# Two-lane scheduling of the recurrent back half, a one-shot reload of the spilled activation quarter, and longer delays before several stores

A Trainium2 kernel in Tile, reviewed for correctness before it was run.

## The reference

~~~python
import jax, jax.numpy as jnp
from jax import lax
import numpy as np
D_MODEL = 1024
BATCH = 1
SEQ = 1024
DEPTH = 1
DEC_BATCH = 8
DEC_SEQ = 1
PAST_LEN = 2048
PAGE_SIZE = 128
D_RNN = D_MODEL
N_RNN_BLOCKS = 16
RNN_BLOCK = D_RNN // N_RNN_BLOCKS
CONV_WIDTH = 4
LRU_C = 8.0
HEAD_DIM = 64
H_G = 8
ATTN_GROUPS = ((128, 1), (512, 4), (2048, 16))
N_GROUPS = 3
D_ATTN = H_G * HEAD_DIM
Q_BLOCK = 128
ALIBI_MAX = 8.0
EPS = 1e-6
NEG_INF = -1e30
SPLIT_SIZES = (D_RNN, D_RNN, N_GROUPS * D_ATTN, N_GROUPS * D_ATTN, N_GROUPS * D_ATTN, D_ATTN, D_MODEL, D_MODEL)
D_IN = 2 * D_RNN + 3 * N_GROUPS * D_ATTN + D_ATTN + 2 * D_MODEL
kernel_name = "hawk_dilated_alibi_hybrid_step"
def split_points():
    pts, acc = [], 0
    for s in SPLIT_SIZES[:-1]:
        acc += s
        pts.append(acc)
    return pts
def rms_norm(x, gain):
    x32 = x.astype(jnp.float32)
    y = x32 * lax.rsqrt(jnp.mean(x32 * x32, axis=-1, keepdims=True) + EPS)
    return (y * gain.astype(jnp.float32)).astype(x.dtype)
def alibi_slopes():
    n = N_GROUPS * H_G
    s = 2.0 ** (-ALIBI_MAX * jnp.arange(1, n + 1, dtype=jnp.float32) / n)
    return s.reshape(N_GROUPS, H_G)
def causal_conv(u, buf, conv_w, conv_b):
    T = u.shape[1]
    ext = jnp.concatenate([buf.astype(u.dtype), u], axis=1)
    out = conv_b
    for tap in range(CONV_WIDTH):
        out = out + ext[:, tap:tap + T] * conv_w[tap]
    return out, ext[:, -(CONV_WIDTH - 1):]
def rg_lru(xc, h0, w_a, b_a, w_x, b_x, lam):
    B, T, C = xc.shape
    xb = xc.reshape(B, T, N_RNN_BLOCKS, RNN_BLOCK)
    r = jax.nn.sigmoid((jnp.einsum('btnc,ncd->btnd', xb, w_a).reshape(B, T, C) + b_a).astype(jnp.float32))
    i = jax.nn.sigmoid((jnp.einsum('btnc,ncd->btnd', xb, w_x).reshape(B, T, C) + b_x).astype(jnp.float32))
    log_a = -LRU_C * r * jax.nn.softplus(-lam.astype(jnp.float32))
    a = jnp.exp(log_a)
    b = jnp.sqrt(-jnp.expm1(2.0 * log_a)) * i * xc.astype(jnp.float32)
    b = b.at[:, 0].add(a[:, 0] * h0.astype(jnp.float32))
    def combine(left, right):
        a_l, b_l = left
        a_r, b_r = right
        return a_l * a_r, a_r * b_l + b_r
    _, h = lax.associative_scan(combine, (a, b), axis=1)
    return h.astype(xc.dtype), h[:, -1].astype(h0.dtype)
def dilated_attention_prompt(q, k, v, window, dilation, slopes):
    B, S, H, E = q.shape
    L = S // dilation
    nb = -(-L // Q_BLOCK)
    Lp = nb * Q_BLOCK
    max_steps = window // dilation
    def to_blocks(t):
        t = t.reshape(B, L, dilation, H, E).transpose(0, 2, 1, 3, 4)
        t = jnp.pad(t, ((0, 0), (0, 0), (0, Lp - L), (0, 0), (0, 0)))
        return t.reshape(B, dilation, nb, Q_BLOCK, H, E)
    def with_prev(t):
        prev = jnp.pad(t, ((0, 0), (0, 0), (1, 0), (0, 0), (0, 0), (0, 0)))[:, :, :-1]
        return jnp.concatenate([prev, t], axis=3)
    qb = to_blocks(q)
    kc = with_prev(to_blocks(k))
    vc = with_prev(to_blocks(v))
    s = jnp.einsum('brnqhe,brnkhe->brnhqk', qb, kc, preferred_element_type=jnp.float32) * (HEAD_DIM ** -0.5)
    qi = jnp.arange(Q_BLOCK)
    kj = jnp.arange(2 * Q_BLOCK)
    steps = Q_BLOCK + qi[:, None] - kj[None, :]
    key_sub = jnp.arange(nb)[:, None] * Q_BLOCK - Q_BLOCK + kj[None, :]
    mask = ((steps >= 0) & (steps <= max_steps))[None] & (key_sub >= 0)[:, None, :]
    bias = -slopes[:, None, None] * (steps * dilation).astype(jnp.float32)[None]
    s = jnp.where(mask[None, None, :, None], s + bias[None, None, None], NEG_INF)
    lse = jax.nn.logsumexp(s, axis=-1)
    p = jnp.exp(s - lse[..., None])
    o = jnp.einsum('brnhqk,brnkhe->brnqhe', p.astype(vc.dtype), vc)
    def from_blocks(t):
        t = t.reshape((B, dilation, Lp) + t.shape[4:])[:, :, :L]
        t = jnp.moveaxis(t, 1, 2)
        return t.reshape((B, S) + t.shape[3:])
    return from_blocks(o), from_blocks(jnp.swapaxes(lse, -1, -2))
def dilated_attention_sample(q, k, v, kv_buf, window, dilation, slopes):
    T = q.shape[1]
    Wb = kv_buf.shape[1]
    k_all = jnp.concatenate([kv_buf[:, :, 0].astype(k.dtype), k], axis=1)
    v_all = jnp.concatenate([kv_buf[:, :, 1].astype(v.dtype), v], axis=1)
    steps = jnp.arange(window // dilation + 1)
    idx = Wb + jnp.arange(T)[:, None] - steps[None, :] * dilation
    valid = idx >= 0
    idx_c = jnp.maximum(idx, 0)
    kg = jnp.take(k_all, idx_c, axis=1)
    vg = jnp.take(v_all, idx_c, axis=1)
    s = jnp.einsum('bthe,btkhe->bhtk', q, kg, preferred_element_type=jnp.float32) * (HEAD_DIM ** -0.5)
    bias = -slopes[:, None, None] * (steps * dilation).astype(jnp.float32)[None, None, :]
    s = jnp.where(valid[None, None], s + bias[None], NEG_INF)
    lse = jax.nn.logsumexp(s, axis=-1)
    p = jnp.exp(s - lse[..., None])
    o = jnp.einsum('bhtk,btkhe->bthe', p.astype(vg.dtype), vg)
    return o, jnp.swapaxes(lse, 1, 2)
def merge_dilations(outs, lses):
    o = jnp.stack(outs)
    w = jax.nn.softmax(jnp.stack(lses), axis=0)
    return jnp.sum(o * w[..., None].astype(o.dtype), axis=0)
def hybrid_layer(x, conv_buf, h0, kv_bufs, norm_pre, norm_post, w_in, conv_w, conv_b,
                 lru_w_a, lru_b_a, lru_w_x, lru_b_x, lru_lambda, w_rnn_out, w_attn_out, w_out):
    B, T, _ = x.shape
    xn = rms_norm(x, norm_pre)
    proj = xn @ w_in
    u, z_rnn, q, k, v, z_attn, g_rnn, g_attn = jnp.split(proj, split_points(), axis=-1)
    uc, conv_new = causal_conv(u, conv_buf, conv_w, conv_b)
    h, h_last = rg_lru(uc, h0, lru_w_a, lru_b_a, lru_w_x, lru_b_x, lru_lambda)
    y_rnn = (h * jax.nn.silu(z_rnn)) @ w_rnn_out
    q = q.reshape(B, T, N_GROUPS, H_G, HEAD_DIM)
    k = k.reshape(B, T, N_GROUPS, H_G, HEAD_DIM)
    v = v.reshape(B, T, N_GROUPS, H_G, HEAD_DIM)
    slopes = alibi_slopes()
    outs, lses, kv_new = [], [], []
    for g, (window, dilation) in enumerate(ATTN_GROUPS):
        if kv_bufs is None:
            o, lse = dilated_attention_prompt(q[:, :, g], k[:, :, g], v[:, :, g], window, dilation, slopes[g])
            keep = min(window, T)
            kv_new.append(jnp.stack([k[:, -keep:, g], v[:, -keep:, g]], axis=2))
        else:
            o, lse = dilated_attention_sample(q[:, :, g], k[:, :, g], v[:, :, g], kv_bufs[g], window, dilation, slopes[g])
            kv_new.append(jnp.stack([k[:, :, g], v[:, :, g]], axis=2))
        outs.append(o)
        lses.append(lse)
    y_attn = merge_dilations(outs, lses).reshape(B, T, D_ATTN)
    y_attn = (y_attn * jax.nn.silu(z_attn)) @ w_attn_out
    mixed = jax.nn.sigmoid(g_rnn) * y_rnn + jax.nn.sigmoid(g_attn) * y_attn
    out = rms_norm(mixed @ w_out, norm_post)
    return x + out, conv_new, h_last, kv_new
def setup_inputs(seed: int = 0) -> dict:
    key = jax.random.key(seed)
    ks = jax.random.split(key, 24)
    f32 = jnp.float32
    nrm = lambda k, shape, scale: jax.random.normal(k, shape, f32) * scale
    a_c = jax.random.uniform(ks[0], (DEPTH, D_RNN), f32, 0.9, 0.999)
    a = a_c ** (1.0 / LRU_C)
    lam = jnp.log(a) - jnp.log1p(-a)
    def kv_cache(k, window):
        return nrm(k, (DEPTH, DEC_BATCH, min(window, PAST_LEN), 2, H_G, HEAD_DIM), 1.0)
    return {
        "x_prompt": nrm(ks[1], (BATCH, SEQ, D_MODEL), 1.0),
        "x_sample": nrm(ks[2], (DEC_BATCH, DEC_SEQ, D_MODEL), 1.0),
        "state_conv": nrm(ks[3], (DEPTH, DEC_BATCH, CONV_WIDTH - 1, D_RNN), 1.0),
        "state_h": nrm(ks[4], (DEPTH, DEC_BATCH, D_RNN), 0.5),
        "cache_kv_w128": kv_cache(ks[5], ATTN_GROUPS[0][0]),
        "cache_kv_w512": kv_cache(ks[6], ATTN_GROUPS[1][0]),
        "cache_kv_w2048": kv_cache(ks[7], ATTN_GROUPS[2][0]),
        "norm_pre": 1.0 + nrm(ks[8], (DEPTH, D_MODEL), 0.05),
        "norm_post": 1.0 + nrm(ks[9], (DEPTH, D_MODEL), 0.05),
        "w_in": nrm(ks[10], (DEPTH, D_MODEL, D_IN), D_MODEL ** -0.5),
        "conv_w": nrm(ks[11], (DEPTH, CONV_WIDTH, D_RNN), CONV_WIDTH ** -0.5),
        "conv_b": nrm(ks[12], (DEPTH, D_RNN), 0.01),
        "lru_w_a": nrm(ks[13], (DEPTH, N_RNN_BLOCKS, RNN_BLOCK, RNN_BLOCK), RNN_BLOCK ** -0.5),
        "lru_b_a": nrm(ks[14], (DEPTH, D_RNN), 0.01),
        "lru_w_x": nrm(ks[15], (DEPTH, N_RNN_BLOCKS, RNN_BLOCK, RNN_BLOCK), RNN_BLOCK ** -0.5),
        "lru_b_x": nrm(ks[16], (DEPTH, D_RNN), 0.01),
        "lru_lambda": lam,
        "w_rnn_out": nrm(ks[17], (DEPTH, D_RNN, D_MODEL), D_RNN ** -0.5),
        "w_attn_out": nrm(ks[18], (DEPTH, D_ATTN, D_MODEL), D_ATTN ** -0.5),
        "w_out": nrm(ks[19], (DEPTH, D_MODEL, D_MODEL), D_MODEL ** -0.5),
    }
def reference(x_prompt, x_sample, state_conv, state_h, cache_kv_w128, cache_kv_w512, cache_kv_w2048,
              norm_pre, norm_post, w_in, conv_w, conv_b, lru_w_a, lru_b_a, lru_w_x, lru_b_x, lru_lambda,
              w_rnn_out, w_attn_out, w_out):
    yp, ys = x_prompt, x_sample
    conv_p, conv_s, h_p, h_s = [], [], [], []
    kvp = ([], [], [])
    kvs = ([], [], [])
    for l in range(DEPTH):
        params = (norm_pre[l], norm_post[l], w_in[l], conv_w[l], conv_b[l], lru_w_a[l], lru_b_a[l],
                  lru_w_x[l], lru_b_x[l], lru_lambda[l], w_rnn_out[l], w_attn_out[l], w_out[l])
        zeros_conv = jnp.zeros((yp.shape[0], CONV_WIDTH - 1, D_RNN), yp.dtype)
        zeros_h = jnp.zeros((yp.shape[0], D_RNN), state_h.dtype)
        yp, cp, hp, kv_p = hybrid_layer(yp, zeros_conv, zeros_h, None, *params)
        ys, cs, hs, kv_s = hybrid_layer(ys, state_conv[l], state_h[l],
                                        (cache_kv_w128[l], cache_kv_w512[l], cache_kv_w2048[l]), *params)
        conv_p.append(cp)
        conv_s.append(cs)
        h_p.append(hp)
        h_s.append(hs)
        for g in range(N_GROUPS):
            kvp[g].append(kv_p[g])
            kvs[g].append(kv_s[g])
    return (yp, ys, jnp.stack(conv_p), jnp.stack(conv_s), jnp.stack(h_p), jnp.stack(h_s),
            jnp.stack(kvp[0]), jnp.stack(kvs[0]), jnp.stack(kvp[1]), jnp.stack(kvs[1]),
            jnp.stack(kvp[2]), jnp.stack(kvs[2]))
_drawn_inputs = setup_inputs
def setup_inputs(seed=0):
    import zlib
    import numpy as np
    out = dict(_drawn_inputs(seed))
    spreads = {}
    factors = {'lru_b_a': 21.964, 'lru_b_x': 8.0}
    for name, (base, spread) in spreads.items():
        noise = np.random.default_rng([zlib.crc32(name.encode()), seed]).standard_normal(out[name].shape)
        drawn = base * np.exp(spread * noise) if base else spread * noise
        out[name] = __import__('jax').numpy.asarray(drawn.astype(out[name].dtype))
    for name, factor in factors.items():
        out[name] = (out[name] * factor).astype(out[name].dtype)
    return out
~~~

## The kernel before

This version passed the check below.

Parts that the change does not touch are left out, as marked.

~~~python
from collections import deque
from contextlib import ExitStack
import concourse.bass as bass
import concourse.tile as tile
from concourse import mybir
from concourse._compat import with_exitstack
F32 = mybir.dt.float32
F32R = mybir.dt.float32r
AF = mybir.ActivationFunctionType
OP = mybir.AluOpType
AX = mybir.AxisListType
D = 1024
SEQ = 1024
DB = 8
NT = SEQ + DB
KB = D // 128
CHUNKS = ((0, 256), (256, 384), (640, 392))
EARLY = ((0, 256), (256, 256), (512, 256), (768, 264))
GROUPS = ((0, 1), (2, 3), (4, 5), (6, 7, 8))
DIL = (1, 4, 16)
WIN = (128, 512, 2048)
COL_U, COL_Z, COL_Q, COL_K, COL_V = 0, 1024, 2048, 3584, 5120
COL_ZA, COL_GR, COL_GA = 6656, 7168, 8192
EPS = 1e-6
BIG = 1e30
NSLOT = 45
WARM, WARM_STEP = 46, 7
GATES = [(kind, b) for kind in range(2) for b in range(8)]
LATE_GATES = 8
FIRST = [("u", 0), ("u", 1), ("g", 0), ("g", 1), ("z", 0), ("z", 1), ("u", 2), ("u", 3)]
PAIRS = [("u", 4), ("g", 2), ("u", 6), ("z", 2), ("v", 0), ("g", 4), ("v", 4), ("z", 4), ("v", 8), ("g", 6),
         ("a", 0), ("z", 6), ("v", 2), ("a", 2), ("v", 6), ("v", 10)]
HALF = 520
OPS = 4
STEP = 3400
SPARE = 5
KY, VY = 3000, 4000
SLOPES = [[2.0 ** (-8.0 * (g * 8 + h + 1) / 24.0) for h in range(8)] for g in range(3)]
def f32(ap):
    return ap.bitcast(F32)
class Arena:
# ... lines 42 to 46 left out
    def get(self, shape, dtype, name):
# ... lines 48 to 52 left out
        t = self.pool.tile(shape, dtype, tag=f"s{s}", name=f"{name}_{self.k}")
        self.of[id(t)] = (s, t)
        return t
    def free(self, *ts):
        for t in ts:
            s, _ = self.of.pop(id(t))
            self.slots.append(s)
class Room:
# ... lines 61 to 65 left out
    def __call__(self, j, shape, dtype=F32):
        return self.arena.pool.tile(shape, dtype, tag=f"s{self.slots[j]}", name=f"room{j}")
    def shrink(self, n):
        while len(self.slots) > n:
            self.arena.slots.append(self.slots.pop())
    def close(self):
        self.arena.slots.extend(self.slots)
@with_exitstack
def hybrid_step(ctx: ExitStack, tc: tile.TileContext, I, O):
    nc = tc.nc
    const = ctx.enter_context(tc.tile_pool(name="const", bufs=1))
    small = ctx.enter_context(tc.tile_pool(name="small", bufs=2))
    arena_pool = ctx.enter_context(tc.tile_pool(name="arena", bufs=1))
    dram = ctx.enter_context(tc.tile_pool(name="dram", bufs=1, space=bass.MemoryType.DRAM))
    psum = ctx.enter_context(tc.tile_pool(name="psum", bufs=1, space=bass.MemoryType.PSUM))
# ... lines 81 to 83 left out
    MODES = {"wide": {"pj": (0, 1, 2, 3), "s": (4, 5, 6), "o": (7,)},
# ... lines 85 to 87 left out
    banks = psum.tile([128, 8, 512], F32, name="banks")
# ... lines 89 to 93 left out
    clk = [0.0]
    waiting, lanes, busy = [], {}, set()
    def later(delay, fn):
        waiting.append((clk[0] + delay, fn))
    def spawn(lane, gen, delay=0):
        lanes.setdefault(lane, deque()).append([clk[0] + delay, gen])
    def step(lane):
        q = lanes[lane]
        busy.add(lane)
# ... lines 103 to 111 left out
    def tick():
        while waiting and waiting[0][0] <= clk[0]:
            waiting.pop(0)[1]()
        for lane in list(lanes):
            if lane in lanes and lane not in busy and lanes[lane][0][0] <= clk[0]:
                step(lane)
    def force():
        free = [(q[0][0], n) for n, q in lanes.items() if n not in busy]
        if waiting and (not free or waiting[0][0] <= min(free)[0]):
            waiting.pop(0)[1]()
        else:
# ... lines 123 to 129 left out
    def flush():
        until(lambda: not lanes)
        while waiting:
            waiting.pop(0)[1]()
    def mm(out, lhsT, rhs, start, stop):
# ... lines 135 to 161 left out
    WL = []
# ... lines 163 to 324 left out
    W = Weights()
    ident = const.tile([128, 128], F32, name="ident")
# ... lines 327 to 349 left out
    par = const.tile([128, KB, 40], F32, name="par")
    gain = const.tile([128, KB], F32, name="gain")
# ... lines 352 to 365 left out
    X = {(h, k): new([128, 2, HALF], F32R, f"x{h}_{k}") for h in range(2) for k in range(KB)}
# ... lines 367 to 372 left out
    def rstd_of(ss, n):
        v = small.tile([128, 4, 4], F32, tag="rstd", name="rstd")
# ... lines 375 to 385 left out
    def norm_group(gi):
# ... lines 387 to 389 left out
        ss = small.tile([128, len(tbs)], F32, tag="ss", name="ss")
        junks = [new([128, D], F32, "junk") for _ in tbs]
        if gi == 3:
            nc.vector.memset(ss, 1.0)
        for q, tb in enumerate(tbs):
            m = rows_of(tb)
            junk = junks[q]
# ... lines 397 to 406 left out
        for c in (slice(0, 512), slice(512, D)):
            for q, tb in enumerate(tbs):
                m = rows_of(tb)
                if q % 2:
                    nc.scalar.activation(xin[tb][:m, c], xin[tb][:m, c], AF.Copy, scale=r[:m, q:q + 1])
                else:
                    nc.vector.tensor_scalar(xin[tb][:m, c], xin[tb][:m, c], r[:m, q:q + 1], None, op0=OP.mult)
        yield
        for k in range(KB):
            p = ps_tile("s")
            for q, tb in enumerate(tbs):
                m = rows_of(tb)
                tr(p[:, q * 128:q * 128 + m], xin[tb][:m, k * 128:(k + 1) * 128], ident[:m, :m])
            if gi == 0 and k < 3:
                keep_warm(WARM_STEP)
            hi, lo = (xn_of(k, part, c0, n) for part in range(2))
            nc.scalar.activation(hi, p[:, :n], AF.Copy, scale=gain[:, k:k + 1])
            nc.vector.scalar_tensor_tensor(lo, p[:, :n], gain[:, k:k + 1], f32(hi), op0=OP.mult, op1=OP.subtract)
            if k < KB - 1:
                yield
# ... lines 427 to 445 left out
    FULL = slice(0, 128)
    ahead = []
    def project(evac, chunks=EARLY):
        wh, wl = W.use()
        for c0, n in chunks:
            p = yield from chunk_product(c0, n, wh, wl, FULL, KB, xn_of)
            evac(c0, n, p)
            if c0 + n == NT:
                W.done()
            yield None
    SX = {}
    xd = dram.tile([4, 128, HALF], F32, name="xd")
    def make_sums():
        add = lambda on, to, a, b: on.tensor_tensor(to, a, b, op=OP.add)
        sub = lambda to, a, b: nc.vector.tensor_tensor(to, a, b, op=OP.subtract)
        hi, lo = (lambda t: f32(t[:, 0])), (lambda t: f32(t[:, 1]))
        for k in range(4):
            while len(ar.slots) < 6:
                yield 500
            x11, x12, x21, x22 = X[0, k], X[0, k + 4], X[1, k], X[1, k + 4]
            ta, tb = (new([128, 2, HALF], F32, "xsum") for _ in range(2))
            add(nc.gpsimd, ta[:, 0], hi(x21), lo(x21))
            add(nc.vector, ta[:, 1], hi(x22), lo(x22))
            add(nc.vector, tb[:, 0], hi(x11), lo(x11))
            add(nc.vector, tb[:, 1], hi(x12), lo(x12))
            nc.sync.dma_start(xd[k], ta[:, 0])
            yield 2000
            def both(name, src):
                t = SX[name, k] = new([128, 2, HALF], F32R, name)
                nc.scalar.activation(t[:, 0], src, AF.Copy)
                return lambda: sub(t[:, 1], src, f32(t[:, 0]))
            add(nc.vector, ta[:, 1], ta[:, 0], ta[:, 1])
            s1 = both("s1", ta[:, 1])
            sub(ta[:, 0], tb[:, 0], ta[:, 0])
            yield 1500
            s3 = both("s3", ta[:, 0])
            sub(tb[:, 0], ta[:, 1], tb[:, 0])
            s1()
            yield 1500
            s2 = both("s2", tb[:, 0])
            sub(tb[:, 1], tb[:, 1], tb[:, 0])
            s3()
            yield 1500
            s4 = both("s4", tb[:, 1])
            s2()
            yield 1000
            s4()
            ar.free(ta, tb)
            yield 500
    def x21_back():
        for k in range(0, 4, 2):
            while len(ar.slots) < 4:
                yield 500
            t = new([128, 2, HALF], F32, "xsum")
            nc.sync.dma_start(t, xd[k:k + 2].rearrange("k p c -> p k c"))
            yield 3500
            for q in range(2):
                x = X[1, k + q] = new([128, 2, HALF], F32R, "x1b")
                nc.scalar.activation(x[:, 0], t[:, q], AF.Copy)
                nc.vector.tensor_tensor(x[:, 1], t[:, q], f32(x[:, 0]), op=OP.subtract)
            ar.free(t)
    STEPS = (("b11", "x11"), ("t2", "s2"), ("t3", "s3"), ("t1", "s1"), ("b21", "x12"), ("t4", "x22"), ("b22", "s4"))
    def x_op(name, k):
        if name[0] == "s":
            return SX[name, k]
        return X[int(name[1]) - 1, k + 4 * (int(name[2]) - 1)]
    def project_pair(close, last=False):
        i = W.use_pair()
        ta = new([128, 2, HALF], F32, "qa")
        quarter = lambda t, q: t[:, q].rearrange("p (c n) -> p c n", c=2)
        c11, c22 = quarter(ta, 0), quarter(ta, 1)
        for step, (wname, xname) in enumerate(STEPS):
            w = W.op(i, wname)
            if step == 1:
                tb = new([128, 2, HALF], F32, "qb")
                c21, c12 = quarter(tb, 0), quarter(tb, 1)
            p2 = ps_tile("c", 2)[:, :, :HALF // 2]
            for c in range(2):
                for k in range(4):
                    x = x_op(xname, k)[:, :, HALF // 2 * c:HALF // 2 * (c + 1)]
                    mm3(p2[:, c], w[:, 0, k], w[:, 1, k], x[:, 0], x[:, 1], k == 0, k == 3)
                    if k % 2:
                        W.work()
                        yield None
            add = lambda to, by: nc.vector.tensor_tensor(to, p2, by, op=OP.add)
            if step == 0:
                nc.scalar.activation(c11, p2, AF.Copy)
            elif step == 1:
                add(c12, c11)
            elif step == 2:
                add(c21, c12)
            elif step == 3:
                add(c12, c12)
                add(c22, c21)
            elif step == 4:
                add(c11, c11)
            elif step == 5:
                add(c21, c21)
            else:
                add(c12, c12)
            yield None
            W.drop(i, wname)
            if last and step == 3:
                for k in range(4):
                    ar.free(SX.pop(("s1", k)))
                spawn("sums", x21_back())
            if step == 4:
                later(2500, lambda: close(((0, 0, ta[:, 0]), (1, 1, ta[:, 1])), ta))
        W.pieces.pop(i)
        W.ops.pop(i)
        W.made.pop(i)
        later(2500, lambda: close(((0, 1, tb[:, 0]), (1, 0, tb[:, 1])), tb))
    def leave(dst, quarters, t, width=NT, then=None):
        def out():
# ... lines 560 to 563 left out
            if then:
                then()
        later(3500, out)
    def late_consts():
        C = {}
        base0 = const.tile([128, 256], F32, name="base0")
# ... lines 570 to 575 left out
        base2 = const.tile([128, 128], F32, name="base2")
# ... lines 577 to 582 left out
        qsc = const.tile([128, 3, 4], F32, name="qsc")
# ... lines 584 to 589 left out
        e1 = const.tile([128, 128], F32, name="e1")
        e2 = const.tile([128, 128], F32, name="e2")
        d1 = const.tile([128, 32], F32, name="d1")
        nc.vector.tensor_reduce(out=d1, in_=ident.rearrange("p (h l) -> p l h", h=4), axis=AX.X, op=OP.add)
        nc.vector.tensor_copy(e1.rearrange("p (l r) -> p l r", r=4), d1[:, :, None].to_broadcast([128, 32, 4]))
        d2 = const.tile([128, 2, 8], F32, name="d2")
# ... lines 596 to 600 left out
        k1 = const.tile([128, 4], F32, name="k1")
        nc.vector.tensor_reduce(out=k1, in_=ident.rearrange("p (l r) -> p r l", r=4), axis=AX.X, op=OP.add)
        k2a = const.tile([128, 16], F32, name="k2a")
        nc.vector.tensor_reduce(out=k2a, in_=ident.rearrange("p (l r) -> p r l", r=16), axis=AX.X, op=OP.add)
        k2 = const.tile([128, 8], F32, name="k2")
        nc.vector.tensor_reduce(out=k2, in_=k2a.rearrange("p (b r) -> p b r", r=2), axis=AX.X, op=OP.add)
        C.update(k1=k1, k2=k2)
        m1 = const.tile([128, 4], F32, name="m1")
        nc.vector.tensor_reduce(out=m1, in_=ident.rearrange("p (h l) -> p h l", h=4), axis=AX.X, op=OP.add)
        m2a = const.tile([128, 16], F32, name="m2a")
        nc.vector.tensor_reduce(out=m2a, in_=ident.rearrange("p (h l) -> p h l", h=16), axis=AX.X, op=OP.add)
        m2 = const.tile([128, 8], F32, name="m2")
        nc.vector.tensor_tensor(m2, m2a[:, 0:8], m2a[:, 8:16], op=OP.add)
        C.update(e1=e1, e2=e2, m1=m1, m2=m2)
        it = const.tile([64, 128], F32, name="it")
        nc.gpsimd.iota(it, pattern=[[1, 128]], base=-128, channel_multiplier=0, allow_small_or_imprecise_dtypes=True)
        cf = const.tile([64, 4, 3], F32, name="cf")
        e2n = const.tile([64, 128], F32, name="e2n")
        hm = const.tile([128, 2], F32, name="hm")
# ... lines 620 to 627 left out
        db2 = const.tile([64, DB], F32, name="db2")
        nc.vector.tensor_tensor(db2, ident[:64, 0:DB], ident[:64, 32:32 + DB], op=OP.add)
        one1 = const.tile([128, 1], F32, name="one1")
        nc.gpsimd.memset(one1, 1.0)
        sc = const.tile([128, 3, 64], F32, name="sc")
        n2 = const.tile([128, 3, 40], F32, name="n2")
# ... lines 634 to 637 left out
    spk = const.tile([128, 2, KB], F32, name="spk")
    def lru_consts():
        lam = par[:, :, 7]
        t = const.tile([128, 5, KB], F32, name="lamt")
# ... lines 642 to 657 left out
    EXT = SEQ + 3 + 4 * DB
    CV = EXT - 3
    cst = const.tile([128, KB, 20], F32, name="cst")
    us = const.tile([128, KB, DB], F32, name="us")
    ud = dram.tile([KB, 128, SEQ], F32, name="ud")
    zd = dram.tile([KB, 128, NT], F32, name="zd")
    rxd = dram.tile([KB, 2, 128, NT], F32, name="rxd")
    vd = dram.tile([12, 128, SEQ], F32, name="vd")
    hzd = dram.tile([KB, 128, NT], F32, name="hzd")
    kept_uz = set()
    def proj_uz(what, b):
        t = new([128, NT], F32, what)
        def evac(c0, n, p):
            if what == "u":
                nc.scalar.activation(t[:, c0:c0 + n], p[:, :n], AF.Copy)
            else:
                nc.scalar.activation(t[:, c0:c0 + n], p[:, :n], AF.Sigmoid)
                nc.vector.tensor_tensor(t[:, c0:c0 + n], p[:, :n], t[:, c0:c0 + n], op=OP.mult)
        yield from project(evac)
        def spill():
            if what == "u":
                nc.gpsimd.tensor_copy(us[:, b], t[:, SEQ:])
                nc.sync.dma_start(ud[b], t[:, :SEQ])
            else:
                nc.sync.dma_start(zd[b], t)
            ar.free(t)
            kept_uz.add((what, b))
        later(6000, spill)
    def pair_of(what, i):
        if what == "g":
            kind, b = GATES[i]
            def close(quarters, t):
                nc.scalar.activation(t, t, AF.Sigmoid)
                leave(sgd[kind, b:b + 2], quarters, t)
            return close
        if what == "v":
            g, hp = divmod(i, 4)
            def close(quarters, t):
                o = new([128, 2, 512], F32, "vo")
                d = DIL[g]
                for j, (b, h, q) in enumerate(quarters):
                    dst, src = o[:, j], q[:, :512]
                    if d > 1:
                        dst, src = dst.rearrange("p (r i) -> p i r", r=d), src.rearrange("p (i r) -> p i r", r=d)
                    nc.scalar.activation(dst, src, AF.Copy)
                    if h:
                        nc.gpsimd.tensor_copy(smp[:, 2, i + b], q[:, 512:])
                def out():
                    for j, (b, h, q) in enumerate(quarters):
                        nc.sync.dma_start(vd[i + b].rearrange("p (r a n) -> p r a n", r=d, a=2)[:, :, h],
                                          o[:, j].rearrange("p (r n) -> p r n", r=d))
                    ar.free(t, o)
                later(3500, out)
            return close
        def kept():
            kept_uz.update(((what, i), (what, i + 1)))
        if what in "za":
            def close(quarters, t):
                o = new([128, 2, HALF], F32, "zo")
                nc.scalar.activation(o, t, AF.Sigmoid)
                def rest():
# ... lines 719 to 724 left out
                    leave((zd if what == "z" else zad)[i:i + 2], quarters, t, NT if what == "z" else SEQ,
                          kept if quarters[0][1] else None)
                later(1500, rest)
            return close
        def close(quarters, t):
            for s, h, q in quarters:
                if h:
                    nc.gpsimd.tensor_copy(us[:, i + s], q[:, 512:])
            leave(ud[i:i + 2], quarters, t, SEQ, kept if quarters[0][1] else None)
        return close
    low_w = [const.tile([128, 256], F32R, name=f"low_w{i}") for i in range(1)]
    def clear_low_w():
# ... lines 737 to 740 left out
    def load_lw(b):
        t = lws[b] = small.tile([128, 2, 2, 64], F32, tag="lw", name="lw", bufs=1)
# ... lines 743 to 747 left out
    def lru_front(b):
        while ("u", b) not in kept_uz:
            yield 1000
        L = room["L"]
# ... lines 752 to 760 left out
        lh = small.tile([128, 256], F32R, tag="lh", name="lh", bufs=1)
        ll = low_w[0]
        nc.scalar.activation(lh, lw, AF.Copy)
        for q in range(2):
            rows, ws = slice(64 * q, 64 * q + 64), slice(128 * q, 128 * q + 128)
            nc.vector.tensor_tensor(ll[rows, ws], lw[rows, ws], f32(lh[rows, ws]), op=OP.subtract)
        nc.scalar.activation(r, e[:, 0:CV], AF.Identity, scale=pcol(b, 0), bias=pcol(b, 4))
        yield 1000
# ... lines 769 to 779 left out
        for q in range(2):
            rows, other = slice(64 * q, 64 * q + 64), slice(64 - 64 * q, 128 - 64 * q)
            nc.scalar.activation(xs[q][rows], x[rows], AF.Copy)
            nc.vector.tensor_tensor(xs[q][other], x[rows], f32(xs[q][rows]), op=OP.subtract)
        yield 4000
        if b + 1 < KB:
            load_lw(b + 1)
        yield 4500
        for q in range(2):
            rows = slice(64 * q, 64 * q + 64)
            ws = slice(128 * q, 128 * q + 128)
            for c0, n in CHUNKS:
                p = ps_tile("s")
                cs = slice(c0, c0 + n)
                mm(p[:, :n], lh[:, ws], xs[q][:, cs], start=True, stop=False)
                mm(p[:, :n], ll[:, ws], xs[q][:, cs], start=False, stop=True)
                for gate in range(2):
                    at = 64 * (gate ^ q)
                    nc.scalar.activation((a, t)[gate][rows, cs], p[at:at + 64, :n], AF.Sigmoid,
                                         bias=par[rows, b, 5 + gate:6 + gate])
                yield 1800
        nc.gpsimd.tensor_tensor(x, x, t, op=OP.mult)
        yield 6000
        nc.sync.dma_start(rxd[b, 0], a)
        nc.sync.dma_start(rxd[b, 1], x)
    def lru_back(b):
        while ("z", b) not in kept_uz:
            yield 1000
        L = room["L"]
        L.shrink(4)
        a, x, t, s = (L(j, [128, NT]) for j in range(4))
        nc.sync.dma_start(a, rxd[b, 0])
        nc.sync.dma_start(x, rxd[b, 1])
        yield 8000
        nc.scalar.activation(t, a, AF.Tanh, scale=spk[:, 0, b:b + 1])
        nc.scalar.activation(a, a, AF.Exp, scale=spk[:, 1, b:b + 1])
        nc.scalar.activation(s, t, AF.Sqrt)
        yield 5000
        nc.vector.scalar_tensor_tensor(t, a, 1.0, t, op0=OP.add, op1=OP.mult)
        yield 2000
        nc.vector.tensor_scalar(t, t, -1.0, 1.0, op0=OP.mult, op1=OP.add)
        yield 2000
        nc.vector.scalar_tensor_tensor(s, t, 1.0, s, op0=OP.add, op1=OP.mult)
        yield 2500
        nc.gpsimd.tensor_tensor(s, s, x, op=OP.mult)
        z = L(0, [128, NT])
        nc.sync.dma_start(z, zd[b])
        yield 5000
        nc.vector.tensor_tensor_scan(x[:, :SEQ], t[:, :SEQ], s[:, :SEQ], 0.0, op0=OP.mult, op1=OP.add)
        nc.vector.tensor_tensor(x[:, SEQ:], t[:, SEQ:], par[:, b, 32:40], op=OP.mult)
# ... lines 830 to 834 left out
        nc.sync.dma_start(hzd[b], x)
    def state_out():
        st = new([20, D], F32, "st")
        for half in range(2):
# ... lines 839 to 843 left out
        def out():
# ... lines 845 to 849 left out
            ar.free(st)
        later(2000, out)
    zad = dram.tile([4, 128, SEQ], F32, name="zad")
    zas = const.tile([128, 4, DB], F32, name="zas")
    smp = const.tile([128, 3, 12, DB], F32, name="smp")
    fd = dram.tile([4, 3, 2, SEQ], F32, name="fd")
# ... lines 856 to 865 left out
    def proj_qkv(g, hp, kind):
        t = new([128, SEQ], F32, "qkv"[kind] + "t")
        (qts, kts)[kind][g, hp] = t
        def evac(c0, n, p):
# ... lines 870 to 872 left out
            if kind == 0:
                nc.scalar.activation(dst, src, AF.Copy, scale=C["qsc"][:, g, hp:hp + 1])
                if m < n:
                    nc.scalar.activation(sd, p[:, m:n], AF.Copy, scale=0.125)
            else:
                nc.vector.tensor_copy(dst, src)
                if m < n:
                    nc.vector.tensor_copy(sd, p[:, m:n])
        yield from project(evac)
    kv_out = (O["kv128_p"], O["kv512_p"], O["kv2048_p"])
    def kept(g):
        return {0: [7], 1: [1, 3, 5, 7], 2: list(range(8))}[g]
    def store_rows(g, hp, kind, src, blocks):
        o = kv_out[g]
        off = o.offset + kind * 512 + hp * 128
        n = len(blocks)
        if g == 0:
            nc.sync.dma_start(bass.AP(tensor=o.tensor, offset=off, ap=[[1024, 128], [1, 128]]), src[:, 0])
# ... lines 891 to 893 left out
        else:
            for rr in range(2):
                nc.sync.dma_start(bass.AP(tensor=o.tensor, offset=off + (2 * blocks[0] + rr) * 1024,
                                          ap=[[16384, 64], [2048, n], [1, 128]]), src[64 * rr:64 * rr + 64])
    def load_v(g, hp):
        t = vts[g, hp] = new([128, SEQ], F32, "vt")
        nc.sync.dma_start(t, vd[4 * g + hp])
    def v_rows(g, hp, half):
        vt = vts[g, hp]
        if half == 0:
            vns[g, hp] = new([128, 8, 128], F32, "vn")
        vn = vns[g, hp]
        p = ps_tile("s")
        for q in range(4):
            b = 4 * half + q
            tr(p[:, 128 * q:128 * q + 128], vt[:, 128 * b:128 * b + 128], ident)
        nc.vector.tensor_copy(vn[:, 4 * half:4 * half + 4], p.rearrange("p (b c) -> p b c", b=4))
        if half == 1:
            ar.free(vts.pop((g, hp)))
            bl = kept(g)
            step = bl[1] - bl[0] if len(bl) > 1 else 1
            later(3000, lambda: store_rows(g, hp, 1, vn[:, bl[0]:8:step], bl))
    def k_rows(g, hp):
        bl = kept(g)
        n = len(bl)
        kt = kts[g, hp]
        kn = kns[g, hp] = new([128, n, 4, 32], F32, "kn")
        step = bl[1] - bl[0] if n > 1 else 1
        nc.vector.transpose(kn.rearrange("p b c j -> p b (c j)"),
                            kt.rearrange("p (b x) -> p b x", x=128)[:, bl[0]:8:step])
        o = kv_out[g]
        off = o.offset + hp * 128
        def out():
            for a in range(4):
                src = kn[32 * a:32 * a + 32]
                at = off + 32 * a
                if g == 0:
                    ap, src = [[1024, 32], [32768, 4], [1, 32]], src[:, 0]
                elif g == 1:
                    ap = [[4096, 32], [1024, n], [131072, 4], [1, 32]]
                    at += (bl[0] // 2) * 1024
                else:
                    ap = [[16384, 32], [1024, 2 * n], [524288, 2], [1, 32]]
                    src = src.rearrange("p b (r c) j -> p (b r) c j", r=2)
                nc.sync.dma_start(bass.AP(tensor=o.tensor, offset=at, ap=ap), src)
            ar.free(kns.pop((g, hp)))
        later(3000, out)
    stats = {}
    room = {}
    def attention(g, hp):
        qt, kt = qts[g, hp], kts[g, hp]
        if g == 0:
            stats[hp] = small.tile([128, 3, 2, 2, 8], F32, tag="stat", name="stat")
        st = stats[hp]
        ot = ots[g, hp] = new([128, SEQ], F32, "ot")
        P, PT, PO = {}, {}, {}
        def keys(b):
            if g == 0:
                return (max(0, b - 1), min(b, 1) + 1)
            if g == 1:
                return (b - b % 2, b % 2 + 1)
            return (b, 1)
        def scores(bs):
            ps = [ps_tile("s") for _ in range(2)]
            for b in bs:
                k0, n = keys(b)
                off = 256 * (b % 2)
                for h in range(2):
# ... lines 962 to 964 left out
            for b in bs:
                k0, n = keys(b)
                off = 256 * (b % 2)
                pt = P[b] = room["P"][:, b % 2]
                base = C["base2"] if g == 2 else C["base0"][:, 256 - 128 * n:256]
                for h in range(2):
# ... lines 971 to 976 left out
        def turn(bs):
            for b in bs:
# ... lines 979 to 981 left out
                for h in range(2):
                    for kb in range(n):
                        tr(p[:, (h * n + kb) * 128:(h * n + kb) * 128 + 128],
                           pt[:, h, 128 * kb:128 * kb + 128], ident)
                t = PT[b] = room["PT"][b // 2 % 2][:, b % 2, :2 * n]
                src = p[:, :256 * n].rearrange("p (b c) -> p b c", c=128)
                if b % 2:
                    nc.vector.tensor_copy(t, src)
                else:
                    nc.scalar.activation(t, src, AF.Copy)
        def values(bs):
            vn = vns[g, hp]
            for b in bs:
                k0, n = keys(b)
# ... lines 996 to 1000 left out
                for kb in range(n):
                    for h in range(2):
                        mm(o[64 * h:64 * h + 64, off:off + 128], vn[:, k0 + kb, 64 * h:64 * h + 64],
                           t[:, h * n + kb], start=kb == 0, stop=kb == n - 1)
            if bs[-1] % 4 == 3:
# ... lines 1006 to 1012 left out
                else:
                    dst = ot.rearrange("p (a x) -> p x a", x=16)[:, 8 * f:8 * f + 8]
                    src = o.rearrange("p (x a) -> p x a", x=8)
                nc.scalar.activation(dst, src, AF.Copy)
        pairs = [(2 * i, 2 * i + 1) for i in range(4)]
        for i in range(6):
# ... lines 1019 to 1030 left out
            if i == 5:
                ar.free(vns.pop((g, hp)))
                if g == 2:
                    spawn("merge", merge(hp), 1000)
            yield STEP
    def merge(hp):
        st = stats.pop(hp)
        sv = st.rearrange("p g k h b -> p g (k h b)")
        l1 = small.tile([128, 32, 4], F32, tag="t1", name="l1")
        l2 = small.tile([128, 32, 8], F32, tag="t2", name="l2")
# ... lines 1041 to 1048 left out
        ms = small.tile([128, 2, 3, 16], F32, tag="ms", name="ms")
        nc.vector.tensor_copy(ms[:, :, 0], st[:, 0].rearrange("p k h b -> p k (h b)"))
        for g, nb, off in ((1, 4, 0), (2, 8, 128)):
            t = small.tile([128, 4, nb, 8], F32, tag=f"t{3 - g}", name="pick")
# ... lines 1053 to 1059 left out
        w = small.tile([128, 5, 48], F32, tag="mw", name="mw")
# ... lines 1061 to 1073 left out
        ft = small.tile([48, 128], F32, tag="ft", name="ft")
# ... lines 1075 to 1102 left out
    sd = dram.tile([4, 3, DB, 128], F32, name="sd")
    caches = (I["cache_kv_w128"][0], I["cache_kv_w512"][0], I["cache_kv_w2048"][0])
    kvs_out = (O["kv128_s"], O["kv512_s"], O["kv2048_s"])
    ys = const.tile([128, 4, DB], F32, name="ys")
    S = const.tile([64, 3, 129], F32, name="S")
    nc.gpsimd.memset(S, 0.0)
    sm = const.tile([64, 4], F32, name="sm")
    pT = const.tile([128, 3, 64], F32, name="pT")
    sampled = set()
    def sample(hp):
        q, k, v = (smp[:, kind, hp::4] for kind in range(3))
        sc, n2 = C["sc"], C["n2"]
        qn = small.tile([128, 24], F32, tag="qn", name="qn", bufs=1)
        nc.gpsimd.tensor_copy(qn.rearrange("p (g b) -> p g b", g=3), q)
        n1 = small.tile([128, 3, DB], F32, tag="n1", name="n1")
# ... lines 1118 to 1123 left out
        qr = small.tile([24, 128], F32, tag="ft", name="qr")
# ... lines 1125 to 1170 left out
        V = {}
# ... lines 1172 to 1178 left out
        m = small.tile([64, 3, DB], F32, tag="mn", name="mn", bufs=1)
# ... lines 1180 to 1187 left out
        n1 = small.tile([128, 3, DB], F32, tag="n1", name="yn")
# ... lines 1189 to 1211 left out
    def sample_rows():
        while len(ar.slots) < SPARE:
            yield 1000
        p = ps_tile("s")
# ... lines 1216 to 1227 left out
    def split_ya():
        for hp in range(4):
            h, l = yah[hp], yal[hp] = new([128, NT], F32R, "yah"), new([128, NT], F32R, "yal")
            y = yas.pop(hp)
            nc.scalar.activation(h[:, :SEQ], y, AF.Copy)
            nc.vector.tensor_tensor(l[:, :SEQ], y, f32(h[:, :SEQ]), op=OP.subtract)
            ar.free(y)
            y = ys[:, hp]
            nc.vector.tensor_copy(h[:, SEQ:], y)
            nc.vector.tensor_tensor(l[:, SEQ:], y, f32(h[:, SEQ:]), op=OP.subtract)
            yield 1500
    sgd = dram.tile([2, KB, 128, NT], F32, name="sgd")
    def proj_g(kind, b):
        z = new([128, NT], F32, "sg")
        def evac(c0, n, p):
            nc.scalar.activation(z[:, c0:c0 + n], p[:, :n], AF.Sigmoid)
        yield from project(evac)
        def spill():
            nc.sync.dma_start(sgd[kind, b], z)
            ar.free(z)
        later(2500, spill)
    norm = [norm_group(gi) for gi in range(4)]
    next(norm[0])
# ... lines 1251 to 1304 left out
    next(norm[3])
    half(0)
    half(1, 2)
    turned(3)
    half(2, 2)
    ahead.clear()
    half(3, 2)
    load_par()
    lru_consts()
    for e in started:
        advance(e)
    spawn("sums", make_sums())
    for what, i in FIRST[4:]:
        advance(proj_uz(what, i))
    until(lambda: "sums" not in lanes)
    ar.free(*(X.pop((1, k)) for k in range(4)))
    mode[0] = "pair"
    clear_low_w()
    room["L"] = Room(ar, 5)
    for b in range(KB):
        spawn("lru", lru_front(b))
    for b in range(KB):
        spawn("lru", lru_back(b))
    def lru_end():
        room["L"].close()
        yield 0
    for q, (what, i) in enumerate(PAIRS):
        advance(project_pair(pair_of(what, i), last=q == len(PAIRS) - 1))
        if q == 1:
            C = late_consts()
    ar.free(*(SX.pop((q, k)) for q in ("s2", "s3", "s4") for k in range(4)))
    spawn("lru", lru_end())
    spawn("lru", state_out())
    mode[0] = "attention"
    room["P"] = new([128, 2, 2, 256], F32, "P")
    room["PT"] = [new([128, 2, 4, 128], F32, "PT") for _ in range(2)]
    for hp in range(4):
        for g in range(3):
            load_v(g, hp)
            for kind in (1, 0):
                advance(proj_qkv(g, hp, kind))
            spawn("attention", attention(g, hp), 1000)
        spawn("sample", sample(hp), 1000)
    spawn("sample", sample_rows())
    sgt = {}
    def load_sg(kind, b):
        t = new([128, NT], F32, "sgl")
        nc.sync.dma_start(t, sgd[kind, b])
        sgt[kind, b] = t
    for i, (kind, b) in enumerate(GATES[-LATE_GATES:]):
        if i == LATE_GATES - 2:
            until(lambda: len(merged) == 4 and len(sampled) == 4)
            spawn("split", split_ya())
            mode[0] = "wide"
            ar.free(room["P"], *room["PT"])
        if i == LATE_GATES - 3:
            load_sg(0, 0)
            load_sg(0, 1)
        advance(proj_g(kind, b))
    until(lambda: not waiting)
    ar.free(*X.values())
    hh, hl, mix, mh, ml = [], [], [], [], []
    def load_hz(b):
        z = new([128, NT], F32, "hz")
        nc.sync.dma_start(z, hzd[b])
        later(6000, lambda: split_hz(z))
    def split_hz(z):
        t, l = new([128, NT], F32R, "hzh"), new([128, NT], F32R, "hzl")
        nc.scalar.activation(t, z, AF.Copy)
        nc.vector.tensor_tensor(l, z, f32(t), op=OP.subtract)
        ar.free(z)
        hh.append(t)
        hl.append(l)
    def attn_out(b):
# ... lines 1379 to 1387 left out
        for c0, n in CHUNKS:
            p = yield from chunk_product(c0, n, wh, wl, slice(128 * (b % 2), 128 * (b % 2) + 128), 4, parts(yah, yal))
            nc.vector.tensor_tensor(m[:, c0:c0 + n], p[:, :n], sg[:, c0:c0 + n], op=OP.mult)
            yield None
# ... lines 1392 to 1394 left out
    def rnn_out(b):
# ... lines 1396 to 1402 left out
        for c0, n in CHUNKS:
            cs = slice(c0, c0 + n)
            p = yield from chunk_product(c0, n, wh, wl, FULL, KB, parts(hh, hl))
            nc.vector.tensor_tensor(sg[:, cs], p[:, :n], sg[:, cs], op=OP.mult)
            nc.vector.tensor_tensor(m[:, cs], m[:, cs], sg[:, cs], op=OP.add)
            nc.scalar.activation(h[:, cs], m[:, cs], AF.Copy)
            nc.vector.tensor_tensor(l[:, cs], m[:, cs], f32(h[:, cs]), op=OP.subtract)
            if b == 7:
                W.work()
# ... lines 1412 to 1414 left out
    wt = [None]
    until(lambda: not lanes)
    for b in range(8):
        advance(attn_out(b))
# ... lines 1419 to 1421 left out
    load_sg(1, 1)
    until(lambda: len(hh) == 8)
    for b in range(8):
        advance(rnn_out(b))
# ... lines 1426 to 1435 left out
    ssq = const.tile([128, 9, 4], F32, name="ssq")
    nc.gpsimd.memset(ssq[:, 8], 1.0)
    SHARED = (4, 5, 6)
    ends = {8: (8,), 1: (0, 1), 3: (2, 3), 5: (4, 5), 6: (6,), 7: (7,)}
    def finish(tbs):
        n = len(tbs)
        s = small.tile([128, n], F32, tag="sst", name="sst")
        nc.vector.tensor_reduce(out=s, in_=ssq[:, tbs[0]:tbs[0] + n], axis=AX.X, op=OP.add)
        r = rstd_of(s, 128)
        for q, tb in enumerate(tbs):
            m = 128 if tb < 8 else DB
            o, x = outs[tb], xin.pop(tb)
            dst = O["y_p"][0, tb * 128:(tb + 1) * 128] if tb < 8 else O["y_s"].rearrange("b o d -> (b o) d")
            parts = [slice(0, 512)] if tb in SHARED else [slice(0, 512), slice(512, D)] if tb == 7 else [slice(0, D)]
            for own in parts:
                nc.vector.scalar_tensor_tensor(o[:m, own], o[:m, own], r[:m, q:q + 1], x[:m, own],
                                               op0=OP.mult, op1=OP.add)
                nc.sync.dma_start(dst[:, own], o[:m, own])
            if tb in SHARED:
                c = slice(512, D)
                nc.scalar.activation(o[:m, c], o[:m, c], AF.Copy, scale=r[:m, q:q + 1])
                nc.gpsimd.tensor_tensor(o[:m, c], o[:m, c], x[:m, c], op=OP.add)
                nc.sync.dma_start(dst[:, c], o[:m, c])
            ar.free(x)
    def out_block(s, tb, wts):
# ... lines 1461 to 1479 left out
        junk = small.tile([128, 256], F32, tag="t1", name="junk")
        y = p[:m, :256]
        if tb == 8:
            low = small.tile([DB, 256], F32, tag="t2", name="low")
# ... lines 1484 to 1504 left out
_INS = ["x_prompt", "x_sample", "state_conv", "state_h", "cache_kv_w128", "cache_kv_w512", "cache_kv_w2048",
        "norm_pre", "norm_post", "w_in", "conv_w", "conv_b", "lru_w_a", "lru_b_a", "lru_w_x", "lru_b_x",
        "lru_lambda", "w_rnn_out", "w_attn_out", "w_out"]
_OUTS = [("y_p", (1, 1024, 1024)), ("y_s", (8, 1, 1024)), ("conv_p", (1, 1, 3, 1024)), ("conv_s", (1, 8, 3, 1024)),
# ... lines 1509 to 1512 left out
def kernel(**inputs):
# ... lines 1514 to 1518 left out
    for name in _INS:
        a = _np.ascontiguousarray(inputs[name])
        arrays[f"in_{name}"] = a
        I[name] = nc.dram_tensor(f"in_{name}", a.shape, mybir.dt.from_np(a.dtype), kind="ExternalInput").ap()
    for name, shape in _OUTS:
        O[name] = nc.dram_tensor(f"out_{name}", shape, F32, kind="ExternalOutput").ap()
# ... lines 1525 to 1529 left out
~~~

## The change

The change moves waits off the compute queues. The spilled X21 quarter returns through two DMAs issued together, and its high and low parts are rebuilt after a longer pause, with the subtraction emitted one step after the copy. The second half of each recurrent block now runs in two lanes, `lru` and `lru2`, each with its own four-slot room, once the paired projections are finished. Spills and K/V row stores are also issued later, so that their queues do not stall on data still being produced.

~~~diff
--- before.py
+++ after.py
@@ -492,19 +492,21 @@
             s4()
             ar.free(ta, tb)
             yield 500
     def x21_back():
-        for k in range(0, 4, 2):
-            while len(ar.slots) < 4:
-                yield 500
-            t = new([128, 2, HALF], F32, "xsum")
-            nc.sync.dma_start(t, xd[k:k + 2].rearrange("k p c -> p k c"))
-            yield 3500
-            for q in range(2):
-                x = X[1, k + q] = new([128, 2, HALF], F32R, "x1b")
-                nc.scalar.activation(x[:, 0], t[:, q], AF.Copy)
-                nc.vector.tensor_tensor(x[:, 1], t[:, q], f32(x[:, 0]), op=OP.subtract)
-            ar.free(t)
+        while len(ar.slots) < 6:
+            yield 500
+        ts = [new([128, 2, HALF], F32, "xsum") for _ in range(2)]
+        for q, t in enumerate(ts):
+            nc.sync.dma_start(t, xd[2 * q:2 * q + 2].rearrange("k p c -> p k c"))
+        yield 9000
+        for k in range(4):
+            x = X[1, k] = new([128, 2, HALF], F32R, "x1b")
+            src = ts[k // 2][:, k % 2]
+            nc.scalar.activation(x[:, 0], src, AF.Copy)
+            yield 700
+            nc.vector.tensor_tensor(x[:, 1], src, f32(x[:, 0]), op=OP.subtract)
+        ar.free(*ts)
     STEPS = (("b11", "x11"), ("t2", "s2"), ("t3", "s3"), ("t1", "s1"), ("b21", "x12"), ("t4", "x22"), ("b22", "s4"))
     def x_op(name, k):
         if name[0] == "s":
             return SX[name, k]
@@ -681,9 +683,9 @@
             else:
                 nc.sync.dma_start(zd[b], t)
             ar.free(t)
             kept_uz.add((what, b))
-        later(6000, spill)
+        later(10000, spill)
     def pair_of(what, i):
         if what == "g":
             kind, b = GATES[i]
             def close(quarters, t):
@@ -801,12 +803,10 @@
         nc.gpsimd.tensor_tensor(x, x, t, op=OP.mult)
         yield 6000
         nc.sync.dma_start(rxd[b, 0], a)
         nc.sync.dma_start(rxd[b, 1], x)
-    def lru_back(b):
-        while ("z", b) not in kept_uz:
-            yield 1000
-        L = room["L"]
+    def lru_back(b, own):
+        L = room[own]
         L.shrink(4)
         a, x, t, s = (L(j, [128, NT]) for j in range(4))
         nc.sync.dma_start(a, rxd[b, 0])
         nc.sync.dma_start(x, rxd[b, 1])
@@ -911,9 +911,9 @@
         if half == 1:
             ar.free(vts.pop((g, hp)))
             bl = kept(g)
             step = bl[1] - bl[0] if len(bl) > 1 else 1
-            later(3000, lambda: store_rows(g, hp, 1, vn[:, bl[0]:8:step], bl))
+            later(5000, lambda: store_rows(g, hp, 1, vn[:, bl[0]:8:step], bl))
     def k_rows(g, hp):
         bl = kept(g)
         n = len(bl)
         kt = kts[g, hp]
@@ -936,9 +936,9 @@
                     ap = [[16384, 32], [1024, 2 * n], [524288, 2], [1, 32]]
                     src = src.rearrange("p b (r c) j -> p (b r) c j", r=2)
                 nc.sync.dma_start(bass.AP(tensor=o.tensor, offset=at, ap=ap), src)
             ar.free(kns.pop((g, hp)))
-        later(3000, out)
+        later(5000, out)
     stats = {}
     room = {}
     def attention(g, hp):
         qt, kt = qts[g, hp], kts[g, hp]
@@ -1322,20 +1322,26 @@
     clear_low_w()
     room["L"] = Room(ar, 5)
     for b in range(KB):
         spawn("lru", lru_front(b))
-    for b in range(KB):
-        spawn("lru", lru_back(b))
-    def lru_end():
-        room["L"].close()
+    def lru_end(own):
+        room[own].close()
         yield 0
     for q, (what, i) in enumerate(PAIRS):
         advance(project_pair(pair_of(what, i), last=q == len(PAIRS) - 1))
         if q == 1:
             C = late_consts()
     ar.free(*(SX.pop((q, k)) for q in ("s2", "s3", "s4") for k in range(4)))
-    spawn("lru", lru_end())
-    spawn("lru", state_out())
+    room["L2"] = Room(ar, 4)
+    for b in range(KB):
+        spawn(("lru", "lru2")[b % 2], lru_back(b, ("L", "L2")[b % 2]))
+    spawn("lru", lru_end("L"))
+    spawn("lru2", lru_end("L2"))
+    def states():
+        while "lru2" in lanes:
+            yield 1000
+        yield from state_out()
+    spawn("lru", states())
     mode[0] = "attention"
     room["P"] = new([128, 2, 2, 256], F32, "P")
     room["PT"] = [new([128, 2, 4, 128], F32, "PT") for _ in range(2)]
     for hp in range(4):
~~~

## The check

The check is the build for the chip, then a run in the instruction-level simulator with its race detector on. The run must end, and the outputs must be finite and agree with the reference within bounds. The ways it can end:

A. it passes
B. a data race: two accesses to the same memory (SBUF, PSUM or DRAM) that nothing orders, a PSUM bank conflict among them
C. a semaphore race: a wait that different increments can meet, or an increment or clear that is not ordered with a wait and can change what the wait sees
D. deadlock or hang: instructions wait on each other for ever, whether the build finds the cycle, the simulator stops, or the run times out
E. NaN or inf turns up in an output or on the way
F. wrong values: finite, but they differ from the reference by more than the check allows
G. a read of memory that was never written or still holds another tile's data, or an access out of bounds
H. the build refuses the kernel: no space, an operand or instruction that the hardware rules do not allow, or a check of the builder such as low-precision accumulation
I. the chip stops the program with an error

## The review, before the run

**Two recurrent lanes.**
- Even blocks use lane `lru` with room `L`; odd blocks use `lru2` with `L2`. Both are indexed by `b % 2`, so no room is shared between lanes.
- Within a room, `z = L(0, ...)` retags slot 0 after the last use of `a`, as before.
- `lru_back(1)` may now be emitted beside a late `lru_front(7)`. It needs only `rxd[1]`, emitted long before. Block 7 on `lru2` comes after three other backs, each with more than 20000 of yields, so `rxd[7]` should be emitted by then. Tile orders the DRAM tiles once the write precedes the read in the code.

**Removed guard `while ("z", b) not in kept_uz`.** The last z pair, `("z", 6)`, is followed by four more pairs. Its close chain is 2500 + 1500 + 3500. A pair is 7 × 24 products of 260 columns, about 18 µs, so `zd` is written in time.

**State output.** `states()` polls `"lru2" in lanes`, so `cst` is complete before `state_out`. The visible part of `lru_back` takes no arena slots, so `lru2` can always finish. Polling lanes under forced progress already existed in `make_sums`.

**Arena.** `Room(ar, 4)` is taken just after twelve SX slots are freed. Attention starts with four fewer slots, but both rooms close without needing any, so a blocked `new` can force them to finish. No new SBUF tags appear.

**Longer delays.**
- `spill` frees its own tile, so 10000 holds its slot longer and delays the `kept_uz` entry that `lru_front` polls.
- `kn` is freed inside its own `out`.
- `vn` is freed by attention at `i == 5`, while `store_rows` now comes 5000 later with `STEP = 3400`. That is two steps, so it is in order if the second `v_rows` runs at `i <= 3`. At `i == 4` the store would be emitted after the free. The call site is not shown; values of blocks 4 and 5 set the limit, and an earlier call is natural.

**Reload of X21: least trusted.**
- Shapes are right. `xd[2*q:2*q+2]` fills a `[128, 2, 520]` tile, and `ts[k // 2][:, k % 2]` selects the correct k.
- `xd` was stored before `ta[:, 0]` was overwritten, and Tile tracks that.
- The remaining pair steps use `x12`, `x22` and `s4`, not X21. The next reader is the third EARLY chunk (column 512) of the first K projection.
- Nothing visible waits for lane `sums` before that read, so only the build-time clock orders them.
- From the spawn to that chunk there are three pair steps and two chunks: 3 × 2.6 + 2 × 2.56 ≈ 12.9 µs at 2.4 GHz and one column per cycle.
- The reload needs 9000 + 4 × 700 = 11800, plus the first tick of about 650. That is about 12.45 µs, where the old code needed about 7.65.
- X21 block 3 is read roughly 1 µs into the chunk, so there is a little more slack if the lane is still stepped inside the chunk before that read.
- Rounding each 700 up to a tick of twelve matmuls would use that slack up. Matmuls from an unfinished `lru_front` would widen it.
- `len(ar.slots) < 6` adds risk. Four slots arrive from `s1`, so two more must be free already; polling for more than about 1 µs would miss the deadline.
- A miss shows up as a missing `X[1, k]` key while building. Because `X[1, k]` is published before the yield and its low half written after it, a miss can also be a matmul reading an unwritten low half.

**Numerics.** The arithmetic is unchanged.

The reload budget appears sized to fit just inside the deadline, and the other suspicions close or depend on favourable hidden code. Passing is somewhat more likely than not.

A 57%, B 2%, C 1%, D 7%, E 2%, F 3%, G 13%, H 14%, I 1%

Forecast: A

## The result

The version read memory that it had not written, or went out of bounds.

~~~text
RuntimeError: Attempt to read data for sbuf tensor x1b_325_5605 (id: 449) accessed memory that's potentially conflicting with
  - s4_83_1240 (line 53, id: 110)
~~~

## The repair

A later version passed the same check. Against the failing version:

~~~diff
--- before.py
+++ after.py
@@ -363,18 +363,19 @@
         ar.free(rows)
     def pcol(b, r):
         return par[:, b, r:r + 1]
     X = {(h, k): new([128, 2, HALF], F32R, f"x{h}_{k}") for h in range(2) for k in range(KB)}
     for k in range(KB):
         nc.gpsimd.tensor_scalar(X[0, k][:, :, 512:], ident[:, :16].rearrange("p (a b) -> p a b", a=2), 0.0, None,
                                 op0=OP.mult)
     def xn_of(k, part, c0, n):
         h = c0 // 512
+        until(lambda: (h, k) in X)
         return X[h, k][:, part, c0 - 512 * h:c0 - 512 * h + n]
     def rstd_of(ss, n):
         v = small.tile([128, 4, 4], F32, tag="rstd", name="rstd")
         w = ss.shape[1]
         v0, v1, v2, v3 = (v[:n, q, :w] for q in range(4))
         nc.vector.tensor_scalar(v0, ss[:n], 1.0 / D, EPS, op0=OP.mult, op1=OP.add)
         nc.scalar.activation(v1, v0, AF.Sqrt)
         nc.vector.reciprocal(v2, v1)
         nc.vector.tensor_tensor(v3, v2, v2, op=OP.mult)
@@ -492,25 +493,26 @@
             s4()
             ar.free(ta, tb)
             yield 500
     def x21_back():
         while len(ar.slots) < 6:
             yield 500
         ts = [new([128, 2, HALF], F32, "xsum") for _ in range(2)]
         for q, t in enumerate(ts):
             nc.sync.dma_start(t, xd[2 * q:2 * q + 2].rearrange("k p c -> p k c"))
-        yield 9000
+        yield 8000
         for k in range(4):
-            x = X[1, k] = new([128, 2, HALF], F32R, "x1b")
+            x = new([128, 2, HALF], F32R, "x1b")
             src = ts[k // 2][:, k % 2]
             nc.scalar.activation(x[:, 0], src, AF.Copy)
             yield 700
             nc.vector.tensor_tensor(x[:, 1], src, f32(x[:, 0]), op=OP.subtract)
+            X[1, k] = x
         ar.free(*ts)
     STEPS = (("b11", "x11"), ("t2", "s2"), ("t3", "s3"), ("t1", "s1"), ("b21", "x12"), ("t4", "x22"), ("b22", "s4"))
     def x_op(name, k):
         if name[0] == "s":
             return SX[name, k]
         return X[int(name[1]) - 1, k + 4 * (int(name[2]) - 1)]
     def project_pair(close, last=False):
         i = W.use_pair()
         ta = new([128, 2, HALF], F32, "qa")
~~~

## Which parts matter

Each of these was run through the same check:

- only the part of the repair at lines 372 to 372 (from `return X[h, k][:, part, c0 - 512 * h:c0 - 512 * h + n]`) of the failing version: read memory that it had not written, or went out of bounds, as before
- only the part of the repair at lines 508 to 508 (from `ar.free(*ts)`) of the failing version: read memory that it had not written, or went out of bounds, as before
- the repair without its part at lines 501 to 503 (from `yield 9000`) of the failing version: read memory that it had not written, or went out of bounds, as before
- the repair without its part at lines 508 to 508 (from `ar.free(*ts)`) of the failing version: was refused by the build ("ValueError: min() iterable argument is empty /   line 442, in chunk_product: mm3(p[:, :n], wh[:, k, cols], wl[:, k, cols], of(k, 0, c0, n), of(k, 1, c0, n), k == 0, k == nk - 1) /   line 372, in xn_of: until(lambda: (h, k) in X)")

## Why

**The fault.** `x21_back` makes each tile visible before it is finished. These lines run in one step of the lane:

`x = X[1, k] = new([128, 2, HALF], F32R, "x1b")`
`nc.scalar.activation(x[:, 0], src, AF.Copy)`
`yield 700`

The low half, `nc.vector.tensor_tensor(x[:, 1], src, f32(x[:, 0]), op=OP.subtract)`, is emitted only when the lane resumes. In between, `X[1, k]` exists with its high half written and its low half untouched. The version before had no yield there, so no other code could be emitted between publication and the second write.

The reader is `project`, through `xn_of`, which returns `X[h, k][:, part, ...]` with no test of readiness. The traceback of the fourth run shows that `chunk_product` passes both `of(k, 0, c0, n)` and `of(k, 1, c0, n)` to `mm3`. Chunks from column 512 on use `h = 1`. When such a product is emitted inside the pause, the matmul's read of the low half comes earlier in the code than its write. Tile orders accesses by code order, so nothing makes that read wait for the subtraction.

The tile has taken over a slot of an `s4` tile, freed after the `PAIRS` loop. The low half's bytes therefore still belong to `s4`, which is what the message says of `x1b_325_5605` and `s4_83_1240`.

One step both writes the low half of k and publishes k + 1. Once the loop has begun, the newest key is always half-written until the lane resumes. A reader that catches up while block 3 is the newest key meets that tile and no missing key, so the build can succeed and the fault appear as a read of foreign bytes.

**The repair.** Two changes act together. `x = new(...)` with `X[1, k] = x` after the subtraction makes the key mean that both halves are written. `until(lambda: (h, k) in X)` makes the reader run the lanes until that holds. Every write is then emitted before the read, and Tile orders the engines. This cures the fault; it does not merely silence the checker.

The runs separate these parts:
- The wait alone fails as before, because the early key satisfies it.
- The late assignment alone fails as before, because the early one is still there.
- The repair with lines 501 to 503 left as they were fails as before, although wait and late assignment are both present. Early publication defeats both.
- Without the late assignment the key never appears, the wait runs out of work, and the build stops with `min() iterable argument is empty`.

The shorter `yield 8000` lies in the same part as the removal of the early key, so no run tests it alone. With key and wait correct, the result should not depend on it (not run). Late publication without the wait was not run; it would either pass on timing or raise a missing key.

The longer delays for `spill`, `store_rows` and `out`, and the two recurrent lanes, stay in the passing version and are not the cause.

**Not settled.** The message does not name the reading instruction, the k, or the projection. That the low half was read is inferred from the code: apart from the projections, the only visible reader takes the high half after it is written. How late the lane ran, and whether the `len(ar.slots) < 6` poll delayed it, is not shown either.

## On a chip

Yes, by the code: the read is emitted before the write, so the matmul would take whatever the slot held, here data of `s4`, without an error. If both tiles start at the same slot address, the wrong term is the low half of `s4` in place of the low half of X21, so the loss may be only the precision of the split. Nothing shown measures its size.

## The review in hindsight

The review found the mechanism and then forecast A. It wrote: "Because `X[1, k]` is published before the yield and its low half written after it, a miss can also be a matmul reading an unwritten low half." It also saw that "Nothing visible waits for lane `sums` before that read". Those two lines are the fault; G got 13%.

The step that went wrong is the conclusion: "The reload budget appears sized to fit just inside the deadline". The estimate set about 12.45 µs against about 12.9 µs, plus a little slack. It assumed one column per cycle at 2.4 GHz and a first tick of about 650, and that neither tick rounding nor the six-slot poll used up the margin. The review itself listed those as ways to miss. An estimate of the build clock was thus allowed to stand in for an ordering that no line provides.

The visible code gave a firmer ground. The old loop had no yield between publication and the second write, so the half-written state was new. The new loop publishes k + 1 in the same step that completes k, so a reader that overtakes the lane once the loop has begun lands on the half-written tile. By the review's own figures the reader is the faster one: three products of 256 columns take about 0.32 µs per k, against 0.7 µs for the lane.

## What to carry to other kernels

When a yield is put between two writes of a tile in cooperatively emitted code, check whether the tile's name is already visible to other code at that point. Publish it only after the last write and make the reader wait for the publication, or make the reader wait until the writing lane has ended, as is done for `make_sums`: here a wait on a key set too early did not change the outcome. A delay tuned to finish before the reader arrives orders nothing. When the first read is emitted before the write, Tile's dependency tracking has no earlier write of that part of the tile to wait for.
